# A change to a kernel

A Trainium2 kernel in Tile for eight cores. Each change is traced through the code before it is run; then its result is given, and at the end why.

## The reference

~~~python
import math
import jax, jax.numpy as jnp
from jax import lax
import numpy as np
D_MODEL = 1024
BATCH = 1
SEQ = 256
DEPTH = 2
CHUNK = 64
Q_BLOCK = 128
PLE_DIM = 256
MIX_WIDTH = D_MODEL // 2
POOL_WINDOWS = (2, 4, 8, 16)
POOL_GROUPS = len(POOL_WINDOWS)
POOL_GROUP_DIM = MIX_WIDTH // POOL_GROUPS
CONV_WIDTH = 3
ATTN_HEADS = 4
ATTN_HEAD_DIM = MIX_WIDTH // (2 * ATTN_HEADS)
ATTN_V_DIM = 2 * ATTN_HEAD_DIM
ATTN_QK_WIDTH = ATTN_HEADS * 2 * ATTN_HEAD_DIM
ATTN_V_WIDTH = ATTN_HEADS * ATTN_V_DIM
N_BRANCHES = 3
D_IN = 4 * MIX_WIDTH + 2 * ATTN_QK_WIDTH + ATTN_V_WIDTH + N_BRANCHES * D_MODEL
D_FF = 4 * D_MODEL
EPS = 1e-6
NEG_INF = -1e30
kernel_name = 'hybrid_pool_conv_diffattn_block'
def rms_norm(x, g):
    xf = x.astype(jnp.float32)
    y = xf * lax.rsqrt(jnp.mean(xf * xf, axis=-1, keepdims=True) + EPS)
    return (y * g.astype(jnp.float32)).astype(x.dtype)
def multiscale_pool(a, w, scale):
    b_, s_, _ = a.shape
    af = a.astype(jnp.float32).reshape(b_, s_, POOL_GROUPS, POOL_GROUP_DIM)
    cs = jnp.cumsum(af, axis=1)
    t = jnp.arange(s_)
    outs = []
    for g, win in enumerate(POOL_WINDOWS):
        csg = cs[:, :, g]
        prev = jnp.pad(csg, ((0, 0), (win, 0), (0, 0)))[:, :s_]
        cnt = jnp.minimum(t + 1, win).astype(jnp.float32)[None, :, None]
        outs.append((csg - prev) / cnt - af[:, :, g])
    pooled = jnp.stack(outs, axis=2)
    mixed = jnp.einsum('bsgc,gcd->bsgd', pooled, w.astype(jnp.float32))
    return (mixed.reshape(b_, s_, MIX_WIDTH) * scale.astype(jnp.float32)).astype(a.dtype)
def causal_depthwise_conv(z, w):
    c = z.shape[-1]
    return lax.conv_general_dilated(
        z, w[:, None, :].astype(z.dtype), window_strides=(1,),
        padding=[(CONV_WIDTH - 1, 0)], dimension_numbers=('NWC', 'WIO', 'NWC'),
        feature_group_count=c)
def diff_attention(q1, q2, k1, k2, v, lam):
    b_, s_, h_, d_ = q1.shape
    dv = v.shape[-1]
    nb = s_ // Q_BLOCK
    scale = d_ ** -0.5
    k1, k2, v = (t.transpose(0, 2, 1, 3) for t in (k1, k2, v))
    def to_blocks(q):
        return q.reshape(b_, nb, Q_BLOCK, h_, d_).transpose(1, 0, 3, 2, 4)
    key_chunk = jnp.arange(s_) // CHUNK
    def one_block(args):
        qb1, qb2, bi = args
        q_chunk = (bi * Q_BLOCK + jnp.arange(Q_BLOCK)) // CHUNK
        mask = key_chunk[None, :] <= q_chunk[:, None]
        def probs(q, k):
            s = jnp.einsum('bhqd,bhkd->bhqk', q, k).astype(jnp.float32) * scale
            return jax.nn.softmax(jnp.where(mask, s, NEG_INF), axis=-1)
        att = probs(qb1, k1) - lam * probs(qb2, k2)
        return jnp.einsum('bhqk,bhkd->bhqd', att.astype(v.dtype), v)
    out = lax.map(one_block, (to_blocks(q1), to_blocks(q2), jnp.arange(nb)))
    return out.transpose(1, 0, 3, 2, 4).reshape(b_, s_, h_, dv)
def setup_float32(seed: int = 0) -> dict:
    key = jax.random.key(0)
    ks = jax.random.split(key, 24)
    nrm = lambda k, shape, s: jax.random.normal(k, shape, jnp.float32) * s
    gain = lambda k, shape: 1.0 + 0.1 * jax.random.normal(k, shape, jnp.float32)
    L = DEPTH
    return {
        'x': nrm(ks[0], (BATCH, SEQ, D_MODEL), 1.0),
        'p': nrm(ks[1], (DEPTH, BATCH, SEQ, PLE_DIM), 1.0),
        'norm_mix_g': gain(ks[2], (L, D_MODEL)),
        'w_in': nrm(ks[3], (L, D_MODEL, D_IN), D_MODEL ** -0.5),
        'pool_w': nrm(ks[4], (L, POOL_GROUPS, POOL_GROUP_DIM, POOL_GROUP_DIM), POOL_GROUP_DIM ** -0.5),
        'pool_scale': gain(ks[5], (L, MIX_WIDTH)),
        'conv_w': nrm(ks[6], (L, CONV_WIDTH, MIX_WIDTH), CONV_WIDTH ** -0.5),
        'q_norm_g': gain(ks[7], (L, ATTN_HEAD_DIM)),
        'k_norm_g': gain(ks[8], (L, ATTN_HEAD_DIM)),
        'lam_q1': nrm(ks[9], (L, ATTN_HEAD_DIM), 0.1),
        'lam_k1': nrm(ks[10], (L, ATTN_HEAD_DIM), 0.1),
        'lam_q2': nrm(ks[11], (L, ATTN_HEAD_DIM), 0.1),
        'lam_k2': nrm(ks[12], (L, ATTN_HEAD_DIM), 0.1),
        'sub_norm_g': gain(ks[13], (L, ATTN_V_DIM)),
        'w_pool_out': nrm(ks[14], (L, MIX_WIDTH, D_MODEL), MIX_WIDTH ** -0.5),
        'w_conv_out': nrm(ks[15], (L, MIX_WIDTH, D_MODEL), MIX_WIDTH ** -0.5),
        'w_attn_out': nrm(ks[16], (L, ATTN_V_WIDTH, D_MODEL), ATTN_V_WIDTH ** -0.5),
        'w_o': nrm(ks[17], (L, D_MODEL, D_MODEL), D_MODEL ** -0.5),
        'norm_mlp_g': gain(ks[18], (L, D_MODEL)),
        'w_up': nrm(ks[19], (L, D_MODEL, D_FF), D_MODEL ** -0.5),
        'w_down': nrm(ks[20], (L, D_FF, D_MODEL), D_FF ** -0.5),
        'norm_ple_g': gain(ks[21], (L, D_MODEL)),
        'w_ple_gate': nrm(ks[22], (L, D_MODEL, D_MODEL), D_MODEL ** -0.5),
        'w_ple_proj': nrm(ks[23], (L, PLE_DIM, D_MODEL), PLE_DIM ** -0.5),
    }
def reference_float32(x, p, norm_mix_g, w_in, pool_w, pool_scale, conv_w, q_norm_g, k_norm_g,
              lam_q1, lam_k1, lam_q2, lam_k2, sub_norm_g, w_pool_out, w_conv_out,
              w_attn_out, w_o, norm_mlp_g, w_up, w_down, norm_ple_g, w_ple_gate, w_ple_proj):
    b_, s_, _ = x.shape
    sizes = [MIX_WIDTH, MIX_WIDTH, MIX_WIDTH, MIX_WIDTH,
             ATTN_QK_WIDTH, ATTN_QK_WIDTH, ATTN_V_WIDTH]
    split_at = [int(c) for c in np.cumsum(sizes)]
    h = x
    for i in range(DEPTH):
        u = rms_norm(h, norm_mix_g[i])
        proj = u @ w_in[i]
        a_in, c_x, c_b, c_c, q, k, v, gates = jnp.split(proj, split_at, axis=-1)
        y_a = multiscale_pool(a_in, pool_w[i], pool_scale[i])
        y_b = c_b * causal_depthwise_conv(c_c * c_x, conv_w[i])
        q = q.reshape(b_, s_, ATTN_HEADS, 2, ATTN_HEAD_DIM)
        k = k.reshape(b_, s_, ATTN_HEADS, 2, ATTN_HEAD_DIM)
        v = v.reshape(b_, s_, ATTN_HEADS, ATTN_V_DIM)
        q1 = rms_norm(q[..., 0, :], q_norm_g[i])
        q2 = rms_norm(q[..., 1, :], q_norm_g[i])
        k1 = rms_norm(k[..., 0, :], k_norm_g[i])
        k2 = rms_norm(k[..., 1, :], k_norm_g[i])
        lam_init = 0.8 - 0.6 * math.exp(-0.3 * i)
        lam = (jnp.exp(jnp.sum(lam_q1[i].astype(jnp.float32) * lam_k1[i].astype(jnp.float32)))
               - jnp.exp(jnp.sum(lam_q2[i].astype(jnp.float32) * lam_k2[i].astype(jnp.float32)))
               + lam_init)
        o = diff_attention(q1, q2, k1, k2, v, lam)
        o = rms_norm(o, sub_norm_g[i]) * (1.0 - lam_init)
        y_c = o.reshape(b_, s_, ATTN_V_WIDTH)
        g_a, g_b, g_c = jnp.split(jax.nn.sigmoid(gates), N_BRANCHES, axis=-1)
        merged = (g_a * (y_a @ w_pool_out[i])
                  + g_b * (y_b @ w_conv_out[i])
                  + g_c * (y_c @ w_attn_out[i]))
        h = h + merged @ w_o[i]
        m = rms_norm(h, norm_mlp_g[i])
        h = h + jnp.square(jax.nn.relu(m @ w_up[i])) @ w_down[i]
        e = rms_norm(h, norm_ple_g[i])
        h = h + jax.nn.sigmoid(e @ w_ple_gate[i]) * (p[i] @ w_ple_proj[i])
    return h
_drawn_inputs = setup_float32
def setup_float32(seed=0):
    import zlib
    import numpy as np
    out = dict(_drawn_inputs(seed))
    spreads = {}
    factors = {'lam_q1': 6.337, 'lam_q2': 4.043, 'norm_ple_g': 3.686}
    for name, (base, spread) in spreads.items():
        noise = np.random.default_rng([zlib.crc32(name.encode()), seed]).standard_normal(out[name].shape)
        drawn = base * np.exp(spread * noise) if base else spread * noise
        out[name] = __import__('jax').numpy.asarray(drawn.astype(out[name].dtype))
    for name, factor in factors.items():
        out[name] = (out[name] * factor).astype(out[name].dtype)
    return out
def setup_inputs():
    return {k: jnp.asarray(v).astype(jnp.bfloat16) for k, v in setup_float32(0).items()}
def reference(**inputs):
    out = reference_float32(**{k: v.astype(jnp.float32) for k, v in inputs.items()})
    return jax.tree.map(lambda v: v.astype(jnp.bfloat16), out)
~~~

## The kernel

This version passes the check below.

~~~python
import math
import ml_dtypes
import numpy as np
import concourse.bass as bass
from concourse import mybir
BF = mybir.dt.bfloat16
F32 = mybir.dt.float32
ACTF = mybir.ActivationFunctionType
OP = mybir.AluOpType
AX = mybir.AxisListType
ALL = ("core_a", "core_b", "hbm")
PAIRS = ("core_a", "core_b")
GROUPS = [list(range(8))]
EPS = 1e-6
WIN = (2, 4, 8, 16)
def input_shard_spec():
    return {
        "x": (None, None, ALL),
        "norm_mix_g": (None, ALL),
        "norm_mlp_g": (None, ALL),
        "norm_ple_g": (None, ALL),
        "conv_w": (None, None, PAIRS),
        "w_pool_out": (None, None, ALL),
        "w_conv_out": (None, None, ALL),
        "w_attn_out": (None, None, ALL),
        "w_o": (None, None, ALL),
        "w_up": (None, None, ALL),
        "w_down": (None, ALL, None),
        "w_ple_gate": (None, None, ALL),
        "w_ple_proj": (None, None, ALL),
    }
def _tables():
    bf = ml_dtypes.bfloat16
    shared = np.zeros((128, 128 + 128 + 256), np.float32)
    shared[:, 0:128] = np.eye(128)
    shared[0:64, 128:192] = 1.0 / 64
    shared[64:128, 192:256] = 1.0 / 64
    for c in range(4):
        for k in range(256):
            if k // 64 > c:
                shared[c, 256 + k] = -1e30
    per_core = np.zeros((8, 128, 384), np.float32)
    for pid in range(8):
        win, j = WIN[pid // 2], pid % 2
        m = np.zeros((256, 128), np.float32)
        for q in range(128):
            t = 128 * j + q
            cnt = min(t + 1, win)
            m[max(0, t - win + 1) : t + 1, q] = 1.0 / cnt
            m[t, q] -= 1.0
            per_core[pid, t // 64, 256 + q] = 1.0
        per_core[pid, :, 0:128] = m[0:128]
        per_core[pid, :, 128:256] = m[128:256]
    return shared.astype(bf), per_core.astype(bf)
def kernel(tc, ins, outs):
    nc = tc.nc
    pid = nc.partition_id()
    blk = pid // 2
    half = pid % 2
    shared_np, per_core_np = _tables()
    shared_d = nc.inline_tensor(shared_np, name="tab_shared")
    core_d = nc.inline_tensor(per_core_np, name="tab_core")
    with (
        tc.sbuf_pool(name="wts", bufs=1) as wp,
        tc.sbuf_pool(name="act", bufs=1) as ap,
        tc.psum_pool(name="ps", bufs=8) as pp,
    ):
        def ps(shape, dtype=F32):
            return pp.tile(shape, dtype, tag="ps", name="ps")
        def mm(out, pairs):
            n = len(pairs)
            for i, (a, b) in enumerate(pairs):
                nc.tensor.matmul(out, a, b, start=(i == 0), stop=(i == n - 1))
        def act(out, in_, f, **kw):
            return nc.scalar.activation(out, in_, f, **kw)
        V = nc.vector
        xs = wp.tile([128, 2, 128], BF, name="xs")
        nc.sync.dma_start(out=xs[:], in_=ins["x"][0].rearrange("(t p) c -> p t c", p=128))
        tabs = wp.tile([128, 512], BF, name="tabs")
        nc.scalar.dma_start(out=tabs[:], in_=shared_d[:, :])
        ident = tabs[:, 0:128]
        bd64 = tabs[:, 128:256]
        neg = tabs[:, 256:512]
        tabc = wp.tile([128, 384], BF, name="tabc")
        rows = wp.tile([34, 128], BF, name="rows")
        V.memset(rows[:], 0.0)
        R = {}
        at = 0
        def row_load(name, src, n, c0=0, width=128):
            nonlocal at
            nc.scalar.dma_start(out=rows[at : at + n, c0 : c0 + width], in_=src)
            R.setdefault(name, at)
            at += n
        row_load("mix", ins["norm_mix_g"][:, :], 2)
        row_load("mlp", ins["norm_mlp_g"][:, :], 2)
        row_load("ple", ins["norm_ple_g"][:, :], 2)
        row_load("qn", ins["q_norm_g"][:, :], 2, 0, 64)
        at -= 2
        row_load("qn", ins["q_norm_g"][:, :], 2, 64, 64)
        row_load("kn", ins["k_norm_g"][:, :], 2, 0, 64)
        at -= 2
        row_load("kn", ins["k_norm_g"][:, :], 2, 64, 64)
        row_load("pools", ins["pool_scale"].rearrange("l (g c) -> (l g) c", c=128), 8)
        row_load("conv", ins["conv_w"].rearrange("l k c -> (l k) c"), 6)
        row_load("sub", ins["sub_norm_g"][:, :], 2)
        row_load("lq1", ins["lam_q1"][:, :], 2, 0, 64)
        row_load("lq2", ins["lam_q2"][:, :], 2, 0, 64)
        row_load("lk1", ins["lam_k1"][:, :], 2, 0, 64)
        row_load("lk2", ins["lam_k2"][:, :], 2, 0, 64)
        W = [{} for _ in range(2)]
        C = dict(k=0, v=1, a=2, q=3, cx=4, cc=5, cb=6, g=7)
        base = dict(a=0, cx=512, cb=1024, cc=1536, q=2048, k=2560, v=3072)
        for l in range(2):
            w = W[l]
            w["in"] = wp.tile([128, 8, 1280], BF, name=f"w_in{l}")
            for nm in ("pool", "conv", "attn"):
                w[nm] = wp.tile([128, 4, 128], BF, name=f"w_{nm}{l}")
            w["pw"] = wp.tile([128, 4, 128], BF, name=f"pw{l}")
            w["o"] = wp.tile([128, 8, 128], BF, name=f"w_o{l}")
            w["up"] = wp.tile([128, 8, 512], BF, name=f"w_up{l}")
            w["down"] = wp.tile([128, 4, 1024], BF, name=f"w_down{l}")
            w["gate"] = wp.tile([128, 8, 128], BF, name=f"w_gate{l}")
            w["proj"] = wp.tile([128, 2, 128], BF, name=f"w_proj{l}")
            w["p"] = wp.tile([128, 2, 256], BF, name=f"p{l}")
        def load_layer(l):
            w = W[l]
            win = ins["w_in"][l].rearrange("(k p) c -> p k c", p=128)
            for nm in ("k", "v", "a", "q", "cx", "cc", "cb"):
                nc.sync.dma_start(
                    out=w["in"][:, :, C[nm] * 128 : C[nm] * 128 + 128],
                    in_=win[:, :, bass.ds(blk * 128 + base[nm], 128)],
                )
            for b in range(3):
                nc.sync.dma_start(
                    out=w["in"][:, :, 896 + b * 128 : 1024 + b * 128],
                    in_=win[:, :, bass.ds(pid * 128 + (3584 + b * 1024), 128)],
                )
            if l == 0:
                nc.sync.dma_start(out=tabc[:], in_=core_d[bass.ds(pid, 1)].rearrange("o p c -> p (o c)"))
            nc.sync.dma_start(out=w["pw"][:], in_=ins["pool_w"][l].rearrange("g c d -> c g d"))
            for nm in ("pool", "conv", "attn"):
                nc.sync.dma_start(out=w[nm][:], in_=ins[f"w_{nm}_out"][l].rearrange("(k p) c -> p k c", p=128))
            nc.sync.dma_start(out=w["o"][:], in_=ins["w_o"][l].rearrange("(k p) c -> p k c", p=128))
            nc.sync.dma_start(out=w["up"][:], in_=ins["w_up"][l].rearrange("(k p) c -> p k c", p=128))
            nc.sync.dma_start(out=w["down"][:], in_=ins["w_down"][l].rearrange("(k p) c -> p k c", p=128))
            nc.sync.dma_start(out=w["gate"][:], in_=ins["w_ple_gate"][l].rearrange("(k p) c -> p k c", p=128))
            nc.sync.dma_start(out=w["proj"][:], in_=ins["w_ple_proj"][l].rearrange("(k p) c -> p k c", p=128))
            nc.sync.dma_start(out=w["p"][:], in_=ins["p"][l, 0].rearrange("(t p) c -> p t c", p=128))
        load_layer(0)
        load_layer(1)
        ones = ap.tile([128, 128], BF, name="ones")
        V.memset(ones[:], 1.0)
        onesf = ap.tile([128, 128], F32, name="onesf")
        V.memset(onesf[:], 1.0)
        ones128 = ap.tile([128, 128], BF, name="ones128")
        V.memset(ones128[:], 1.0 / 128)
        epst = ap.tile([128, 1], F32, name="epst")
        V.memset(epst[:], EPS)
        HX = [ap.tile([128, 8, 258], BF, name=f"hx{l}") for l in range(2)]
        H1 = [ap.tile([128, 8, 256], BF, name=f"h1_{l}") for l in range(2)]
        H2 = [ap.tile([128, 8, 256], BF, name=f"h2_{l}") for l in range(2)]
        SQ = {n: ap.tile([128, 256], BF, name=f"sq_{n}") for n in ("x0", "x1", "h1_0", "h1_1", "h2_0", "h2_1")}
        YP = [ap.tile([128, 8, 2, 128], BF, name=f"yp{l}") for l in range(2)]
        YC = [ap.tile([128, 8, 128], BF, name=f"yc{l}") for l in range(2)]
        MG = [ap.tile([128, 8, 256], BF, name="mgall")] * 2
        RS = [ap.tile([128, 8, 256], BF, name=f"rs{l}") for l in range(2)]
        FIN = ap.tile([128, 2, 8, 128], BF, name="fin")
        for l in range(2):
            V.memset(HX[l][:, :, 0:2], 0.0)
        for t in SQ.values():
            V.memset(t[:], 0.0)
        shared = [t[:] for t in (*HX, *H1, *H2, *SQ.values(), *YP, *YC, MG[0], *RS, FIN)]
        with tc.collective(replica_groups=GROUPS, shared_outs=shared, sems=21) as cx:
            sem_it = iter(cx.sems)
            def gather(dst, src, pattern, kind="repeat"):
                s = next(sem_it)
                inc = cx.remote_dma_broadcast_einops(dst, src, remote_sem=s, **{kind: pattern})
                cx.wait_inc(s, inc, acquire=[dst])
            def send_ssq(name, h):
                sq = ap.tile([128, 256], BF, name="hsq")
                act(sq[:], h, ACTF.Square)
                sp = ps([128, 256])
                mm(sp[:], [(ones[:], sq[:])])
                row = ap.tile([1, 256], BF, name=f"ssq_row_{name}")
                act(row[:], sp[0:1, :], ACTF.Copy)
                gather(SQ[name][0:8, :], row[:], "R p f -> S (R p) f")
            def log_ms(name):
                sp = ps([128, 256])
                mm(sp[:], [(ones[:], SQ[name][:])])
                lg = ap.tile([128, 256], F32, name="lg")
                act(lg[:], sp[:], ACTF.Ln, scale=1.0 / 1024, bias=epst[:])
                return lg
            def rstd_col(name, scale=1.0):
                cp = ps([128, 2])
                for t in range(2):
                    mm(cp[:, t : t + 1], [(SQ[name][:, t * 128 : t * 128 + 128], ones[:, 0:1])])
                lc = ap.tile([128, 2], F32, name="lc")
                act(lc[:], cp[:], ACTF.Ln, scale=1.0 / 1024, bias=epst[:])
                rc = ap.tile([128, 2], F32, name=f"rc_{name}")
                act(rc[:], lc[:], ACTF.Exp, scale=-0.5)
                if scale != 1.0:
                    V.tensor_scalar(rc[:], rc[:], scale, None, OP.mult)
                return rc
            vp = ps([128, 34], BF)
            nc.tensor.transpose(vp[:], rows[:], ident[0:34, 0:34])
            vec = ap.tile([128, 34], F32, name="vec")
            V.tensor_copy(vec[:], vp[:])
            def col(name, i=0):
                return vec[:, R[name] + i : R[name] + i + 1]
            xp = ps([128, 256], BF)
            for t in range(2):
                nc.tensor.transpose(xp[:, t * 128 : t * 128 + 128], xs[:, t, :], ident)
            hg0 = ap.tile([128, 256], BF, name="hg0")
            V.tensor_scalar(hg0[:], xp[:], col("mix", 0), None, OP.mult)
            gather(HX[0][:, :, 2:258], hg0[:], "R p f -> S p R f")
            hres = ap.tile([128, 256], F32, name="hres_in")
            V.tensor_copy(hres[:], xp[:])
            send_ssq("x0", hres[:])
            prod = ap.tile([128, 4], F32, name="prod")
            V.tensor_tensor(prod[:], vec[:, R["lq1"] : R["lq1"] + 4], vec[:, R["lk1"] : R["lk1"] + 4], OP.mult)
            lp = ps([128, 4])
            mm(lp[:], [(onesf[:], prod[:])])
            lam_e = ap.tile([128, 4], F32, name="lam_e")
            act(lam_e[:], lp[:], ACTF.Exp)
            nlam = ap.tile([128, 2], F32, name="nlam")
            V.tensor_tensor(nlam[:], lam_e[:, 2:4], lam_e[:, 0:2], OP.subtract)
            gq = ap.tile([128, 2, 2], F32, name="gq")
            bd64f = ap.tile([128, 2], F32, name="bd64f")
            for s in range(2):
                V.tensor_copy(bd64f[:, s : s + 1], bd64[:, s * 64 : s * 64 + 1])
            for l in range(2):
                for s in range(2):
                    V.tensor_scalar(gq[:, l, s : s + 1], col("qn", l), bd64f[:, s : s + 1], 8.0, OP.mult, OP.mult)
            gs = ap.tile([128, 2], F32, name="gs")
            for l in range(2):
                li = 0.8 - 0.6 * math.exp(-0.3 * l)
                V.tensor_scalar(nlam[:, l : l + 1], nlam[:, l : l + 1], -li, None, OP.add)
                V.tensor_scalar(gs[:, l : l + 1], col("sub", l), 1.0 - li, None, OP.mult)
            def prep_layer(l):
                w = W[l]
                pt = ps([128, 4, 128], BF)
                for g in range(4):
                    nc.tensor.transpose(pt[:, g, :], w["pw"][:, g, :], ident)
                pwt = ap.tile([128, 4, 128], BF, name=f"pwt{l}")
                for g in range(4):
                    V.tensor_scalar(pwt[:, g, :], pt[:, g, :], col("pools", l * 4 + g), None, OP.mult)
                fp = ps([128, 4, 128])
                for g in range(4):
                    mm(fp[:, g, :], [(pwt[:, g, :], w["pool"][:, g, :])])
                w["F"] = ap.tile([128, 4, 128], BF, name=f"F{l}")
                V.tensor_copy(w["F"][:], fp[:])
                w["dg"] = ap.tile([128, 3, 128], BF, name=f"dg{l}")
                for k in range(3):
                    V.tensor_scalar(w["dg"][:, k, :], ident, col("conv", l * 3 + k), None, OP.mult)
            def prep_ple(l):
                w = W[l]
                tp = ps([128, 2, 256], BF)
                for k in range(2):
                    for t in range(2):
                        nc.tensor.transpose(tp[:, k, t * 128 : t * 128 + 128], w["p"][:, t, k * 128 : k * 128 + 128], ident)
                pT = ap.tile([128, 2, 256], BF, name=f"pT{l}")
                V.tensor_copy(pT[:], tp[:])
                qp = ps([128, 256])
                if l == 0:
                    mm(qp[:], [(w["proj"][:, k, :], pT[:, k, :]) for k in range(2)])
                else:
                    for t in range(2):
                        mm(qp[:, t * 128 : t * 128 + 128], [(pT[:, k, t * 128 : t * 128 + 128], w["proj"][:, k, :]) for k in range(2)])
                w["pp"] = ap.tile([128, 256], F32, name=f"pp{l}")
                act(w["pp"][:], qp[:], ACTF.Copy)
            for l in range(2):
                w = W[l]
                win = w["in"]
                hx = HX[l]
                def wcol(nm, k, n=128):
                    return win[:, k, C[nm] * 128 : C[nm] * 128 + n]
                hmy = ap.tile([128, 8, 130], BF, name="hmy")
                V.tensor_copy(hmy[:], hx[:, :, bass.ds(half * 128, 130)])
                kp = ps([128, 256])
                mm(kp[:], [(wcol("k", k), hx[:, k, 2:258]) for k in range(8)])
                qp = ps([128, 128])
                mm(qp[:], [(wcol("q", k), hmy[:, k, 2:130]) for k in range(8)])
                lg = log_ms(f"x{l}")
                rb = ap.tile([128, 258], F32, name="rb")
                V.memset(rb[:, 0:2], 0.0)
                act(rb[:, 2:258], lg[:], ACTF.Exp, scale=-0.5)
                rc = rstd_col(f"x{l}")
                rmy = ap.tile([128, 130], F32, name="rmy")
                V.tensor_copy(rmy[:], rb[:, bass.ds(half * 128, 130)])
                rmy2 = ap.tile([128, 130], F32, name="rmy2")
                V.tensor_tensor(rmy2[:], rmy[:], rmy[:], OP.mult)
                qk = ap.tile([128, 384], F32, name="qk")
                V.tensor_tensor(qk[:, 0:256], kp[:], rb[:, 2:258], OP.mult)
                V.tensor_tensor(qk[:, 256:384], qp[:], rmy[:, 2:130], OP.mult)
                sqk = ap.tile([128, 384], BF, name="sqk")
                act(sqk[:], qk[:], ACTF.Square)
                vap = [ps([128, 256]) for _ in range(2)]
                va = ap.tile([128, 2, 256], BF, name="va")
                for t in range(2):
                    mm(vap[t][:], [(hx[:, k, 2 + t * 128 : 130 + t * 128], wcol("v", k, 256)) for k in range(8)])
                nqk = ps([128, 384])
                mm(nqk[:], [(bd64, sqk[:])])
                lqk = ap.tile([128, 384], F32, name="lqk")
                act(lqk[:], nqk[:], ACTF.Ln, bias=epst[:])
                rqk = ap.tile([128, 384], F32, name="rqk")
                act(rqk[:], lqk[:], ACTF.Exp, scale=-0.5)
                for t in range(2):
                    act(va[:, t, :], vap[t][:], ACTF.Copy, scale=rc[:, t : t + 1])
                qkn = ap.tile([128, 512], BF, name="qkn")
                V.scalar_tensor_tensor(qkn[:, 0:256], qk[:, 0:256], col("kn", l), rqk[:, 0:256], OP.mult, OP.mult)
                for s in range(2):
                    V.scalar_tensor_tensor(qkn[:, 256 + s * 128 : 384 + s * 128], qk[:, 256:384], gq[:, l, s : s + 1], rqk[:, 256:384], OP.mult, OP.mult)
                sp = ps([128, 2, 256])
                for s in range(2):
                    mm(sp[:, s, :], [(tabc[:, 256:384], neg), (qkn[:, 256 + s * 128 : 384 + s * 128], qkn[:, 0:256])])
                nmx = ap.tile([128, 2], F32, name="nmx")
                V.tensor_reduce(nmx[:], sp[:], AX.X, OP.max, negate=True)
                pr = ap.tile([128, 2, 256], BF, name="pr")
                sums = ap.tile([128, 2], F32, name="sums")
                for s in range(2):
                    act(pr[:, s, :], sp[:, s, :], ACTF.Exp, bias=nmx[:, s : s + 1], accum_out=sums[:, s : s + 1])
                cxp = ps([128, 130])
                mm(cxp[:], [(wcol("cx", k), hmy[:, k, :]) for k in range(8)])
                ccp = ps([128, 130])
                mm(ccp[:], [(wcol("cc", k), hmy[:, k, :]) for k in range(8)])
                cbp = ps([128, 128])
                mm(cbp[:], [(wcol("cb", k), hmy[:, k, 2:130]) for k in range(8)])
                t1 = ap.tile([128, 130], F32, name="t1")
                V.tensor_tensor(t1[:], cxp[:], rmy2[:], OP.mult)
                z = ap.tile([128, 130], BF, name="z")
                V.tensor_tensor(z[:], ccp[:], t1[:], OP.mult)
                cb = ap.tile([128, 128], F32, name="cb")
                V.tensor_tensor(cb[:], cbp[:], rmy[:, 2:130], OP.mult)
                if l == 0:
                    prep_layer(0)
                cvp = ps([128, 128])
                mm(cvp[:], [(w["dg"][:, k, :], z[:, k : k + 128]) for k in range(3)])
                ypc = ap.tile([128, 2, 128], BF, name="ypc")
                V.tensor_tensor(ypc[:, 1, :], cvp[:], cb[:], OP.mult)
                plp = ps([128, 128])
                mm(plp[:], [(va[:, t, 128:256], tabc[:, t * 128 : t * 128 + 128]) for t in range(2)])
                act(ypc[:, 0, :], plp[:], ACTF.Copy)
                gather(YP[l][:], ypc[:], "R p b f -> S p R b f")
                rs = ap.tile([128, 2], F32, name="rs_")
                V.reciprocal(rs[:], sums[:])
                V.tensor_scalar(rs[:, 1:2], rs[:, 1:2], nlam[:, l : l + 1], None, OP.mult)
                p2 = ap.tile([128, 256], BF, name="p2")
                V.tensor_scalar(p2[:], pr[:, 1, :], rs[:, 1:2], None, OP.mult)
                att = ap.tile([128, 256], BF, name="att")
                V.scalar_tensor_tensor(att[:], pr[:, 0, :], rs[:, 0:1], p2[:], OP.mult, OP.add)
                tp = ps([128, 2, 128], BF)
                for t in range(2):
                    nc.tensor.transpose(tp[:, t, :], att[:, t * 128 : t * 128 + 128], ident)
                attT = ap.tile([128, 2, 128], BF, name="attT")
                V.tensor_copy(attT[:], tp[:])
                op_ = ps([128, 128])
                mm(op_[:], [(va[:, t, 0:128], attT[:, t, :]) for t in range(2)])
                sqo = ap.tile([128, 128], BF, name="sqo")
                act(sqo[:], op_[:], ACTF.Square)
                nop_ = ps([128, 128])
                mm(nop_[:], [(ones128[:], sqo[:])])
                lo = ap.tile([128, 128], F32, name="lo")
                act(lo[:], nop_[:], ACTF.Ln, bias=epst[:])
                ro = ap.tile([128, 128], F32, name="ro")
                act(ro[:], lo[:], ACTF.Exp, scale=-0.5)
                yc = ap.tile([128, 128], BF, name="yc")
                V.scalar_tensor_tensor(yc[:], op_[:], gs[:, l : l + 1], ro[:], OP.mult, OP.mult)
                gather(YC[l][:], yc[:], "R p f -> S p R f")
                gt = ap.tile([128, 3, 256], F32, name="gt")
                for b in range(3):
                    gp = ps([128, 256])
                    mm(gp[:], [(win[:, k, 896 + b * 128 : 1024 + b * 128], hx[:, k, 2:258]) for k in range(8)])
                    V.tensor_tensor(gt[:, b, :], gp[:], rb[:, 2:258], OP.mult)
                act(gt[:], gt[:], ACTF.Exp, scale=-1.0)
                V.tensor_scalar(gt[:], gt[:], 1.0, None, OP.add)
                V.reciprocal(gt[:], gt[:])
                prep_ple(l)
                def yv(t, b, i):
                    if b is None:
                        return t[:, 2 * i : 2 * i + 2, :]
                    return t[:, 2 * i : 2 * i + 2, b, :]
                m0 = ps([128, 256])
                mm(m0[:], [(w["F"][:, i, :], yv(YP[l], 0, i)) for i in range(4)])
                m1 = ps([128, 256])
                mm(m1[:], [(w["conv"][:, i, :], yv(YP[l], 1, i)) for i in range(4)])
                ma = ap.tile([128, 256], F32, name="ma")
                V.tensor_tensor(ma[:], m0[:], gt[:, 0, :], OP.mult)
                mb = ap.tile([128, 256], F32, name="mb")
                V.tensor_tensor(mb[:], m1[:], gt[:, 1, :], OP.mult)
                V.tensor_tensor(ma[:], ma[:], mb[:], OP.add)
                m2 = ps([128, 256])
                mm(m2[:], [(w["attn"][:, i, :], yv(YC[l], None, i)) for i in range(4)])
                mc = ap.tile([128, 256], F32, name="mc")
                V.tensor_tensor(mc[:], m2[:], gt[:, 2, :], OP.mult)
                mg = ap.tile([128, 256], BF, name="mg")
                V.tensor_tensor(mg[:], mc[:], ma[:], OP.add)
                gather(MG[l][:], mg[:], "R p f -> S p R f")
                hgm = ap.tile([128, 256], F32, name="hgm")
                V.tensor_scalar(hgm[:], hres[:], col("mlp", l), None, OP.mult)
                op1 = ps([128, 256])
                mm(op1[:], [(w["o"][:, k, :], MG[l][:, k, :]) for k in range(8)])
                hg1 = ap.tile([128, 256], BF, name="hg1")
                V.scalar_tensor_tensor(hg1[:], op1[:], col("mlp", l), hgm[:], OP.mult, OP.add)
                gather(H1[l][:], hg1[:], "R p f -> S p R f")
                h1 = ap.tile([128, 256], F32, name=f"h1r{l}")
                V.tensor_tensor(h1[:], op1[:], hres[:], OP.add)
                send_ssq(f"h1_{l}", h1[:])
                hid = ap.tile([128, 4, 256], BF, name="hid")
                for m in range(4):
                    up = ps([128, 256])
                    mm(up[:], [(w["up"][:, k, m * 128 : m * 128 + 128], H1[l][:, k, :]) for k in range(8)])
                    rl = ap.tile([128, 256], BF, name="rl", bufs=2)
                    act(rl[:], up[:], ACTF.Relu)
                    V.tensor_tensor(hid[:, m, :], rl[:], rl[:], OP.mult)
                lg1 = log_ms(f"h1_{l}")
                r2 = ap.tile([128, 256], F32, name="r2")
                act(r2[:], lg1[:], ACTF.Exp, scale=-1.0)
                dn = ap.tile([128, 8, 256], BF, name="dn")
                for m in range(8):
                    dp = ps([128, 256])
                    mm(dp[:], [(w["down"][:, k, m * 128 : m * 128 + 128], hid[:, k, :]) for k in range(4)])
                    if m % 2:
                        V.tensor_copy(dn[:, m, :], dp[:])
                    else:
                        act(dn[:, m, :], dp[:], ACTF.Copy)
                gather(RS[l][:], dn[:], "R p S f -> S p R f", kind="rearrange")
                if l == 0:
                    prep_layer(1)
                rp = ps([128, 256])
                mm(rp[:], [(ident, RS[l][:, r, :]) for r in range(8)])
                h2 = ap.tile([128, 256], F32, name=f"h2r{l}")
                V.tensor_tensor(h2[:], rp[:], r2[:], OP.mult)
                V.tensor_tensor(h2[:], h2[:], h1[:], OP.add)
                hg2 = ap.tile([128, 256], BF, name="hg2")
                V.tensor_scalar(hg2[:], h2[:], col("ple", l), None, OP.mult)
                gather(H2[l][:], hg2[:], "R p f -> S p R f")
                send_ssq(f"h2_{l}", h2[:])
                if l == 0:
                    gp = ps([128, 256])
                    mm(gp[:], [(w["gate"][:, k, :], H2[l][:, k, :]) for k in range(8)])
                    lg2 = log_ms(f"h2_{l}")
                    r3 = ap.tile([128, 256], F32, name="r3")
                    act(r3[:], lg2[:], ACTF.Exp, scale=-0.5)
                    e = ap.tile([128, 256], F32, name="e")
                    V.tensor_tensor(e[:], gp[:], r3[:], OP.mult)
                    act(e[:], e[:], ACTF.Exp, scale=-1.0)
                    V.tensor_scalar(e[:], e[:], 1.0, None, OP.add)
                    V.reciprocal(e[:], e[:])
                    V.tensor_tensor(e[:], e[:], w["pp"][:], OP.mult)
                    h3 = ap.tile([128, 256], F32, name="h3")
                    V.tensor_tensor(h3[:], e[:], h2[:], OP.add)
                    hg3 = ap.tile([128, 256], BF, name="hg3")
                    V.tensor_scalar(hg3[:], h3[:], col("mix", 1), None, OP.mult)
                    gather(HX[1][:, :, 2:258], hg3[:], "R p f -> S p R f")
                    send_ssq("x1", h3[:])
                    hres = h3
                else:
                    identf = ap.tile([128, 128], F32, name="identf")
                    V.tensor_copy(identf[:], ident)
                    h2t = ps([128, 256])
                    for t in range(2):
                        nc.tensor.transpose(h2t[:, t * 128 : t * 128 + 128], h2[:, t * 128 : t * 128 + 128], identf[:])
                    nrc = rstd_col(f"h2_{l}", -1.0)
                    gp = ps([128, 256])
                    e = ap.tile([128, 256], F32, name="e")
                    fin = ap.tile([128, 2, 128], BF, name="fin_mine")
                    for t in range(2):
                        sl = slice(t * 128, t * 128 + 128)
                        mm(gp[:, sl], [(H2[l][:, k, sl], w["gate"][:, k, :]) for k in range(8)])
                    for t in range(2):
                        sl = slice(t * 128, t * 128 + 128)
                        act(e[:, sl], gp[:, sl], ACTF.Exp, scale=nrc[:, t : t + 1])
                    V.tensor_scalar(e[:], e[:], 1.0, None, OP.add)
                    V.reciprocal(e[:], e[:])
                    V.tensor_tensor(e[:], e[:], w["pp"][:], OP.mult)
                    V.tensor_tensor(fin[:], e[:], h2t[:], OP.add)
                    gather(FIN[:], fin[:], "R p t c -> S p t R c")
            nc.sync.dma_start(
                out=outs[0][0].rearrange("(t p) c -> p t c", p=128),
                in_=FIN[:].rearrange("p t r c -> p t (r c)"),
            )
~~~

## The check

Each version is built for the chip and then run in the instruction-level simulator with its race detector on. The run must end, and the outputs must be finite and agree with the reference within bounds. A version can fail by a data race, a semaphore race, a deadlock, NaN or inf, wrong values, a read of memory that it has not written, or a refusal by the build. The simulator fills memory that was never written with NaN and refuses most reads of bytes that still belong to an earlier tile. Tile gives a tile its slot at its first write; tiles of one tag take their slots in the order in which the code first writes them, while other ready work may be reordered; a deadlock over slots is found when the kernel is built.

## Change 1, to the kernel above

~~~diff
--- before.py
+++ after.py
@@ -70,10 +70,34 @@
         def mm(out, pairs):
             n = len(pairs)
             for i, (a, b) in enumerate(pairs):
-                nc.tensor.matmul(out, a, b, start=(i == 0), stop=(i == n - 1))
+                r = nc.tensor.matmul(out, a, b, start=(i == 0), stop=(i == n - 1))
+                if i == 0:
+                    first = r
+            return first
         def act(out, in_, f, **kw):
             return nc.scalar.activation(out, in_, f, **kw)
         V = nc.vector
+        nc.scalar.preload_act_table_set("natural_log_exp_and_others")
+        def after(i, j):
+            tc.add_manual_dep(
+                i.ins,
+                j.ins.name,
+                mybir.DependencyInfo(mybir.DependencyClass.Sync, mybir.DependencyReason.DATA),
+                reason="pace the weight loads",
+            )
+        loads = []
+        def load(out, in_, gate=None):
+            d = nc.sync.dma_start(out=out, in_=in_)
+            if gate is not None:
+                after(d, gate)
+            if len(loads) >= 2:
+                after(d, loads[-2])
+            loads.append(d)
+        def sigmoid_from(t):
+            act(t, t, ACTF.Exp, scale=-1.0)
+            V.tensor_scalar(t, t, 1e18, None, OP.min)
+            act(t, t, ACTF.Ln, bias=1.0)
+            act(t, t, ACTF.Exp, scale=-1.0)
         xs = wp.tile([128, 2, 128], BF, name="xs")
         nc.sync.dma_start(out=xs[:], in_=ins["x"][0].rearrange("(t p) c -> p t c", p=128))
         tabs = wp.tile([128, 512], BF, name="tabs")
@@ -122,32 +146,40 @@
             w["gate"] = wp.tile([128, 8, 128], BF, name=f"w_gate{l}")
             w["proj"] = wp.tile([128, 2, 128], BF, name=f"w_proj{l}")
             w["p"] = wp.tile([128, 2, 256], BF, name=f"p{l}")
-        def load_layer(l):
+        def load_in(l, names, gate=None):
             w = W[l]
             win = ins["w_in"][l].rearrange("(k p) c -> p k c", p=128)
-            for nm in ("k", "v", "a", "q", "cx", "cc", "cb"):
-                nc.sync.dma_start(
-                    out=w["in"][:, :, C[nm] * 128 : C[nm] * 128 + 128],
-                    in_=win[:, :, bass.ds(blk * 128 + base[nm], 128)],
-                )
-            for b in range(3):
-                nc.sync.dma_start(
-                    out=w["in"][:, :, 896 + b * 128 : 1024 + b * 128],
-                    in_=win[:, :, bass.ds(pid * 128 + (3584 + b * 1024), 128)],
-                )
-            if l == 0:
-                nc.sync.dma_start(out=tabc[:], in_=core_d[bass.ds(pid, 1)].rearrange("o p c -> p (o c)"))
-            nc.sync.dma_start(out=w["pw"][:], in_=ins["pool_w"][l].rearrange("g c d -> c g d"))
+            for nm in names:
+                if nm[0] == "g":
+                    b = int(nm[1])
+                    load(w["in"][:, :, 896 + b * 128 : 1024 + b * 128], win[:, :, bass.ds(pid * 128 + (3584 + b * 1024), 128)], gate)
+                else:
+                    load(w["in"][:, :, C[nm] * 128 : C[nm] * 128 + 128], win[:, :, bass.ds(blk * 128 + base[nm], 128)], gate)
+        def load_out(l, gate=None):
+            w = W[l]
+            load(w["pw"][:], ins["pool_w"][l].rearrange("g c d -> c g d"), gate)
             for nm in ("pool", "conv", "attn"):
-                nc.sync.dma_start(out=w[nm][:], in_=ins[f"w_{nm}_out"][l].rearrange("(k p) c -> p k c", p=128))
-            nc.sync.dma_start(out=w["o"][:], in_=ins["w_o"][l].rearrange("(k p) c -> p k c", p=128))
-            nc.sync.dma_start(out=w["up"][:], in_=ins["w_up"][l].rearrange("(k p) c -> p k c", p=128))
-            nc.sync.dma_start(out=w["down"][:], in_=ins["w_down"][l].rearrange("(k p) c -> p k c", p=128))
-            nc.sync.dma_start(out=w["gate"][:], in_=ins["w_ple_gate"][l].rearrange("(k p) c -> p k c", p=128))
-            nc.sync.dma_start(out=w["proj"][:], in_=ins["w_ple_proj"][l].rearrange("(k p) c -> p k c", p=128))
-            nc.sync.dma_start(out=w["p"][:], in_=ins["p"][l, 0].rearrange("(t p) c -> p t c", p=128))
-        load_layer(0)
-        load_layer(1)
+                load(w[nm][:], ins[f"w_{nm}_out"][l].rearrange("(k p) c -> p k c", p=128), gate)
+        def load_o(l, gate=None):
+            load(W[l]["o"][:], ins["w_o"][l].rearrange("(k p) c -> p k c", p=128), gate)
+        def load_up(l, gate=None, parts=range(4)):
+            for q in parts:
+                load(W[l]["up"][:, 2 * q : 2 * q + 2, :], ins["w_up"][l].rearrange("(k p) c -> p k c", p=128)[:, 2 * q : 2 * q + 2, :], gate)
+        def load_down(l, gate=None):
+            for q in range(4):
+                load(W[l]["down"][:, q, :], ins["w_down"][l, q * 128 : q * 128 + 128, :], gate)
+        def load_ple(l, gate=None):
+            w = W[l]
+            load(w["gate"][:], ins["w_ple_gate"][l].rearrange("(k p) c -> p k c", p=128), gate)
+            load(w["proj"][:], ins["w_ple_proj"][l].rearrange("(k p) c -> p k c", p=128), gate)
+            load(w["p"][:], ins["p"][l, 0].rearrange("(t p) c -> p t c", p=128), gate)
+        nc.scalar.dma_start(out=tabc[:], in_=core_d[bass.ds(pid, 1)].rearrange("o p c -> p (o c)"))
+        load_in(0, ("k", "q", "v", "a", "cx", "cc", "cb", "g0", "g1", "g2"))
+        load_out(0)
+        load_o(0)
+        load_up(0)
+        load_down(0)
+        load_ple(0)
         ones = ap.tile([128, 128], BF, name="ones")
         V.memset(ones[:], 1.0)
         onesf = ap.tile([128, 128], F32, name="onesf")
@@ -249,9 +281,6 @@
                     mm(fp[:, g, :], [(pwt[:, g, :], w["pool"][:, g, :])])
                 w["F"] = ap.tile([128, 4, 128], BF, name=f"F{l}")
                 V.tensor_copy(w["F"][:], fp[:])
-                w["dg"] = ap.tile([128, 3, 128], BF, name=f"dg{l}")
-                for k in range(3):
-                    V.tensor_scalar(w["dg"][:, k, :], ident, col("conv", l * 3 + k), None, OP.mult)
             def prep_ple(l):
                 w = W[l]
                 tp = ps([128, 2, 256], BF)
@@ -272,12 +301,18 @@
                 w = W[l]
                 win = w["in"]
                 hx = HX[l]
+                w["dg"] = ap.tile([128, 3, 128], BF, name=f"dg{l}")
                 def wcol(nm, k, n=128):
                     return win[:, k, C[nm] * 128 : C[nm] * 128 + n]
                 hmy = ap.tile([128, 8, 130], BF, name="hmy")
                 V.tensor_copy(hmy[:], hx[:, :, bass.ds(half * 128, 130)])
                 kp = ps([128, 256])
-                mm(kp[:], [(wcol("k", k), hx[:, k, 2:258]) for k in range(8)])
+                first = mm(kp[:], [(wcol("k", k), hx[:, k, 2:258]) for k in range(8)])
+                if l == 1:
+                    load_in(1, ("cb", "g0", "g1", "g2"), first)
+                    load_out(1, first)
+                    load_o(1, first)
+                    load_up(1, first)
                 qp = ps([128, 128])
                 mm(qp[:], [(wcol("q", k), hmy[:, k, 2:130]) for k in range(8)])
                 lg = log_ms(f"x{l}")
@@ -331,8 +366,8 @@
                 V.tensor_tensor(z[:], ccp[:], t1[:], OP.mult)
                 cb = ap.tile([128, 128], F32, name="cb")
                 V.tensor_tensor(cb[:], cbp[:], rmy[:, 2:130], OP.mult)
-                if l == 0:
-                    prep_layer(0)
+                for k in range(3):
+                    V.tensor_scalar(w["dg"][:, k, :], ident, col("conv", l * 3 + k), None, OP.mult)
                 cvp = ps([128, 128])
                 mm(cvp[:], [(w["dg"][:, k, :], z[:, k : k + 128]) for k in range(3)])
                 ypc = ap.tile([128, 2, 128], BF, name="ypc")
@@ -366,15 +401,13 @@
                 yc = ap.tile([128, 128], BF, name="yc")
                 V.scalar_tensor_tensor(yc[:], op_[:], gs[:, l : l + 1], ro[:], OP.mult, OP.mult)
                 gather(YC[l][:], yc[:], "R p f -> S p R f")
+                prep_layer(l)
                 gt = ap.tile([128, 3, 256], F32, name="gt")
                 for b in range(3):
                     gp = ps([128, 256])
                     mm(gp[:], [(win[:, k, 896 + b * 128 : 1024 + b * 128], hx[:, k, 2:258]) for k in range(8)])
                     V.tensor_tensor(gt[:, b, :], gp[:], rb[:, 2:258], OP.mult)
-                act(gt[:], gt[:], ACTF.Exp, scale=-1.0)
-                V.tensor_scalar(gt[:], gt[:], 1.0, None, OP.add)
-                V.reciprocal(gt[:], gt[:])
-                prep_ple(l)
+                sigmoid_from(gt[:])
                 def yv(t, b, i):
                     if b is None:
                         return t[:, 2 * i : 2 * i + 2, :]
@@ -408,7 +441,12 @@
                 hid = ap.tile([128, 4, 256], BF, name="hid")
                 for m in range(4):
                     up = ps([128, 256])
-                    mm(up[:], [(w["up"][:, k, m * 128 : m * 128 + 128], H1[l][:, k, :]) for k in range(8)])
+                    first = mm(up[:], [(w["up"][:, k, m * 128 : m * 128 + 128], H1[l][:, k, :]) for k in range(8)])
+                    if m == 0 and l == 0:
+                        load_in(1, ("k", "q", "v", "a"), first)
+                    if m == 0 and l == 1:
+                        load_down(1, first)
+                        load_ple(1, first)
                     rl = ap.tile([128, 256], BF, name="rl", bufs=2)
                     act(rl[:], up[:], ACTF.Relu)
                     V.tensor_tensor(hid[:, m, :], rl[:], rl[:], OP.mult)
@@ -424,8 +462,7 @@
                     else:
                         act(dn[:, m, :], dp[:], ACTF.Copy)
                 gather(RS[l][:], dn[:], "R p S f -> S p R f", kind="rearrange")
-                if l == 0:
-                    prep_layer(1)
+                prep_ple(l)
                 rp = ps([128, 256])
                 mm(rp[:], [(ident, RS[l][:, r, :]) for r in range(8)])
                 h2 = ap.tile([128, 256], F32, name=f"h2r{l}")
@@ -437,15 +474,14 @@
                 send_ssq(f"h2_{l}", h2[:])
                 if l == 0:
                     gp = ps([128, 256])
-                    mm(gp[:], [(w["gate"][:, k, :], H2[l][:, k, :]) for k in range(8)])
+                    first = mm(gp[:], [(w["gate"][:, k, :], H2[l][:, k, :]) for k in range(8)])
+                    load_in(1, ("cx", "cc"), first)
                     lg2 = log_ms(f"h2_{l}")
                     r3 = ap.tile([128, 256], F32, name="r3")
                     act(r3[:], lg2[:], ACTF.Exp, scale=-0.5)
                     e = ap.tile([128, 256], F32, name="e")
                     V.tensor_tensor(e[:], gp[:], r3[:], OP.mult)
-                    act(e[:], e[:], ACTF.Exp, scale=-1.0)
-                    V.tensor_scalar(e[:], e[:], 1.0, None, OP.add)
-                    V.reciprocal(e[:], e[:])
+                    sigmoid_from(e[:])
                     V.tensor_tensor(e[:], e[:], w["pp"][:], OP.mult)
                     h3 = ap.tile([128, 256], F32, name="h3")
                     V.tensor_tensor(h3[:], e[:], h2[:], OP.add)
@@ -470,8 +506,9 @@
                     for t in range(2):
                         sl = slice(t * 128, t * 128 + 128)
                         act(e[:, sl], gp[:, sl], ACTF.Exp, scale=nrc[:, t : t + 1])
-                    V.tensor_scalar(e[:], e[:], 1.0, None, OP.add)
-                    V.reciprocal(e[:], e[:])
+                    V.tensor_scalar(e[:], e[:], 1e18, None, OP.min)
+                    act(e[:], e[:], ACTF.Ln, bias=1.0)
+                    act(e[:], e[:], ACTF.Exp, scale=-1.0)
                     V.tensor_tensor(e[:], e[:], w["pp"][:], OP.mult)
                     V.tensor_tensor(fin[:], e[:], h2t[:], OP.add)
                     gather(FIN[:], fin[:], "R p t c -> S p t R c")
~~~

### Trace

1. The diff, in order.
 - `mm` returns its first matmul.
 - `preload_act_table_set`, `after`, `load` and `sigmoid_from` are new. `load` issues on `nc.sync`, with an edge to a gate and to `loads[-2]`.
 - `load_layer` is split into `load_in`, `load_out`, `load_o`, `load_up`, `load_down` and `load_ple`. The `tabc` load moves to `nc.scalar`.
 - Only layer 0 loads up front. Layer 1 loads are scattered: k, q, v, a after layer 0's first up matmul; cx, cc after layer 0's gate matmul; cb, g0–g2, out, o, up after layer 1's k matmul; down, ple after layer 1's up matmul.
 - The `dg` tile is created at the loop head and filled before `cvp`. `prep_layer(l)` moves after the `YC` gather, and `prep_ple(l)` after the `RS` gather.
 - Three `V.reciprocal` sigmoids become Exp, min, Ln, Exp.
 - Tag `ps`, 8 banks, sees `pt`, `fp`, `tp` and `qp` at other places. No shared buffer, gather or semaphore is added.

2. Are `first` and the edges well formed? Every `mm` call has at least one pair, so `first` is bound at i = 0. `after(d, gate)` passes `d.ins` and the gate's name, so the DMA is the dependent instruction, if the first argument is the dependent one. The code is consistent with that reading only: each gate is written before its DMA. Run by hand: DMA 0 and DMA 1 have no pacing edge; DMA 2 waits on DMA 0 (q-th with n-2). Every edge points backwards in program order, so the pacing edges alone form no cycle.

3. Does each layer 1 weight have a writer before its first read?
 - `kp` reads k (columns 0–127 of `w["in"]`), written by the load after layer 0's up matmul.
 - `qp` reads q (384–511), same batch. `vap` reads `wcol("v", k, 256)`, columns 128–383, that is v and a, same batch.
 - `cxp` and `ccp` read 512–639 and 640–767, written by the load at layer 0's gate matmul.
 - `cbp` reads 768–895 and the gates 896–1279, loaded right after `kp`, written in the code before both.
 - `prep_layer(1)` reads `pw` and `pool`, from `load_out(1, first)`; `m1` and `m2` read `conv` and `attn`, same call. `op1` reads `o`; `up` reads four slices 2q..2q+1, k = 0–7 complete.
 - `dp` reads `down`, four rows q = 0–3, loaded at m == 0 before the `dn` loop. `prep_ple(1)` reads `p` and `proj`, and the final gate product reads `gate`, all from `load_ple(1, first)`.
 Nothing is read before its write in program order, and Tile tracks these RAW edges.

4. Shapes of the new slices. `ins["w_down"][l, q*128 : q*128+128, :]` is [128, 1024], equal to `w["down"][:, q, :]`; row k*128+p lands at [p, k] as before. The local shard has 4096/8 = 512 rows, so q = 3 ends at 512. The up slice is [128, 2, 512] on both sides. Gate names: `nm[0] == "g"` picks only g0–g2, and `int(nm[1])` gives 0, 1, 2.

5. Can the gates deadlock across cores? Take a load gated on layer 0's up matmul. That matmul waits for `H1[0]` from all cores. If the Sync queue holds a load waiting there, could a send needed by another core sit behind it? The sends that `H1[0]` depends on are ancestors of the matmul, hence of the load, so they are scheduled before it. A later send, such as the `h1_0` statistics, might sit behind it if gathers used that queue (the printed lines do not say which), but the load's release does not depend on that send. For layer 1, the `kp` gate needs k and `HX[1]`, whose ancestors precede in the same manner. The last batch waits on up(1), which needs up loads already earlier in the chain. No circle appears.

6. PSUM slots. `kp`, `qp` and `cp` are consumed by vector or scalar work that does not wait on anything later. At the new site of `prep_layer`, `pt` and `fp` (1 KiB and 2 KiB, one bank each) follow `nop_`, whose reader is `lo`, and `op_`, read by `yc`; both are written earlier in the code. `pt` in layer 1 waits on `pw`, gated only by `kp`. At the `prep_ple` site the `dp` tiles are drained by `dn` copies. No tile waits on one created after it, so 8 slots suffice.

7. `dg`: `ap.tile` at the loop head takes its slot at the first write, the three `V.tensor_scalar` lines directly before `cvp`. All three 128-column slices are written, k = 0, 1, 2. `col("conv", l*3+k)` reads `vec`, filled before the loop. `w["F"]` is made after `YC` and first read by `m0`, which follows. `w["pp"]` is made after the `RS` gather; its readers are in the final `e` lines of each layer. The removed `if l == 0` guards hence lose nothing.

8. Sigmoid values. Exp(-x) may be large; `min` with 1e18 caps it. Then 1 + 1e18 is finite, Ln is about 41.4, Exp(-41.4) about 1e-18. For small e, Ln(1+e) is near 0 and the result near 1. At x = 0: e = 1, ln 2 = 0.693, exp(-0.693) = 0.5. The final branch applies Exp with `scale=nrc`, already negated by -1.0, so the same chain holds. Exp carries a budget of 400 ULP in the Trainium skill's activation page, far below bf16 rounding. The operands are fp32 SBUF; `bias=1.0` is an immediate, which ACTIVATE takes. How the builder materialises it is not printed.

9. Activation tables. The skill's ScalarE page puts exp and ln together in `natural_log_exp_and_others` and relu and copy as filler in every set; loads are placed before any activation needing one. A wrong preload would cost time, not values.

10. `tabc` on the Scalar queue with `bass.ds(pid, 1)`. `pid` already feeds sync slices, and `half` feeds vector ones, so the index is not bound to one engine. Its readers, the mask matmul and `plp`, are tracked. Space is unchanged: same tiles, same sizes.

11. Remote hazard on the reused `MG`. A layer 1 `mg` send needs `HX[1]` from all cores, each of which follows that core's `h3`, `h2`, `h1` and so `op1` of layer 0, the last read of `MG`. The moves leave that chain intact.

12. Weighing. No certain fault turns up. The riskiest new access is the late write of layer 1's weights beside reads of the same `w["in"]` tile; the disjoint columns and the program order load-then-`cbp` close it. Remaining doubt lies with the builder's treatment of the manual edges and of `bias=1.0`. The forecast is a pass.

Verdict before the run: it passes the check (chance of passing: 84 in 100).

### Result

The version passed the check.

## Why change 1 passed

A near version produced NaN or inf:

~~~text
concourse.bass_interp.WorkerFailure: Worker process crashed during simulation: 1 (exit code 1), 2 (exit code 1), 3 (exit code 1), 4 (exit code 1), 5 (exit code 1), 6 (exit code 1), 7 (exit code 1), 8 (exit code 1)
Worker 1 raised bass_rust.NonfiniteError: ps_648 has 16384 nan elements, 100%
(The other workers' errors are in this exception's `raised`, and on stderr.)
~~~

From that version to this one:

~~~diff
--- before.py
+++ after.py
@@ -313,5 +313,5 @@
                     load_out(1, first)
                     load_o(1, first)
-                    load_up(1, first, (0, 1))
+                    load_up(1, first)
                 qp = ps([128, 128])
                 mm(qp[:], [(wcol("q", k), hmy[:, k, 2:130]) for k in range(8)])
@@ -402,6 +402,5 @@
                 V.scalar_tensor_tensor(yc[:], op_[:], gs[:, l : l + 1], ro[:], OP.mult, OP.mult)
                 gather(YC[l][:], yc[:], "R p f -> S p R f")
-                if l == 0:
-                    prep_layer(0)
+                prep_layer(l)
                 gt = ap.tile([128, 3, 256], F32, name="gt")
                 for b in range(3):
@@ -410,5 +409,4 @@
                     V.tensor_tensor(gt[:, b, :], gp[:], rb[:, 2:258], OP.mult)
                 sigmoid_from(gt[:])
-                prep_ple(l)
                 def yv(t, b, i):
                     if b is None:
@@ -448,5 +446,4 @@
                         load_in(1, ("k", "q", "v", "a"), first)
                     if m == 0 and l == 1:
-                        load_up(1, first, (2, 3))
                         load_down(1, first)
                         load_ple(1, first)
@@ -466,6 +463,5 @@
                         act(dn[:, m, :], dp[:], ACTF.Copy)
                 gather(RS[l][:], dn[:], "R p S f -> S p R f", kind="rearrange")
-                if l == 0:
-                    prep_layer(1)
+                prep_ple(l)
                 rp = ps([128, 256])
                 mm(rp[:], [(ident, RS[l][:, r, :]) for r in range(8)])
~~~

Layer 1's weights now arrive in pieces during the run, so the easiest thing to break was a read placed, in the code, ahead of the load that fills it. Tile derives dependencies from the order in which the code records accesses, so a later load cannot supply an earlier read. That rule follows from the code and the language's tracking of accesses.

In this version `load_out(1, first)` stands just after layer 1's `kp`, and `prep_layer(l)` comes after the `YC` gather. `load_ple(1, first)` stands in the up loop, and `prep_ple(l)` after the `RS` gather. `load_up(1, first)` brings all four parts before the loop.

The near version called `prep_layer(1)` in layer 0, before `load_out(1, first)`. It called `prep_ple(l)` before `load_ple(1, first)`. It also loaded up parts `(2, 3)` only after the m = 0 matmuls had read k = 4 to 7.

The message says 16384 NaN elements, which is 128 × 128: the size of one read of `pt` in `prep_layer`, while `fp`, and `tp` and `qp` in `prep_ple`, are each read whole. An `up` product would be 128 × 256 = 32768. Tiles of tag `ps` are first written in code order, so those of `prep_layer(1)` come before the other two faulty reads. Its first tile is `pt`; the message names only `ps_648`, but its count fits `pt` and not `fp`. The other two faults were not shown by that run.

On a chip. No chip run of this version is shown, and a pass in the simulator leaves that open.

The trace in hindsight. The forecast was right. Step 3 decided it: it lists `pw`, `p` and `up` of layer 1 with the load that writes each before its read, which are the places where the near version differs. One argument in step 6 is false: some tiles do wait on one created after them. `kp` and `qp` wait for `rb`, which needs the later `sp` of `log_ms`; `op_` is read by `yc`, which needs `ro` from the later `nop_`; `h2t` is read by `fin`, which needs the later `gp`. Only a few tiles are held in each such case, and the build found no slot deadlock, so the conclusion of step 6 stands. Step 12 named the `w["in"]` columns as the riskiest access, while the near run points to `prep_layer(1)`, which reads `pw` and `pool`; step 3 had closed both. Step 2 rested on a guess about the argument order of `add_manual_dep`, step 5 left open which queue the gathers use, and step 8 left open how `bias=1.0` is built. The pass shows that the build accepts the edges and the bias, and that the gates do not hang in the simulator; the argument order itself stays unproved.

To carry over. When up-front weight loads are split and moved into the loop, check for each layer and each slice that the load stands in the code before the first read, prep helpers called for the next layer and the first loop trip included.
